# Two-layer conditioned transformer trunk: gated FFNs around a three-branch mixer

A Trainium2 kernel in Tile, and a series of changes to it. Each change is traced through the code, then its result is given.

The kernel runs two layers, each an FFN, a mixer with pooling, sparse attention and HGRN branches, and a second FFN, with adaptive modulation and normalization between them. Projection weights arrive by DMA in `rp`, are split into high and low F32R parts in `hp`, and `mm3` multiplies them in three matmuls into the four `pm` banks. Almost every activation is a 2 KiB tile of tag "w" in `wp`, which has 71 slots. Side work such as `ada`, `indexer`, `hgrn_head` and `attention` is written as generators, which `Pace` steps between the main matmuls by estimated engine clocks; `Pace` counts the four `pq` banks but no `wp` slots. The order in which the code is traced fixes the data dependencies and the order of first writes in a tag, and the scheduler inserts the semaphores.

## The inputs

The reference program's inputs, by name, type and shape:

~~~text
x: float32 [1, 512, 1024]
c: float32 [1, 1024]
w_ada: float32 [2, 1024, 9216]
b_ada: float32 [2, 9216]
ln_g: float32 [2, 3, 1024]
ln_b: float32 [2, 3, 1024]
ffn_w_in: float32 [2, 2, 1024, 5632]
ffn_w_out: float32 [2, 2, 2816, 1024]
mix_w_in: float32 [2, 1024, 6728]
pool_w: float32 [2, 4, 64, 64]
pool_scale: float32 [2, 256]
rel_bias: float32 [32, 4]
hgrn_lb: float32 [2, 512]
hgrn_norm_g: float32 [2, 512]
w_branch: float32 [2, 1024, 1024]
w_out: float32 [2, 1024, 1024]
~~~

## The kernel

This version passes the check below.

~~~python
import math
from contextlib import ExitStack
import numpy as np
import concourse.bass as bass
import concourse.tile as tile
from concourse import mybir
from concourse._compat import with_exitstack
F32 = mybir.dt.float32
F32R = mybir.dt.float32r
U8 = mybir.dt.uint8
AF = mybir.ActivationFunctionType
ALU = mybir.AluOpType
AX = mybir.AxisListType
P = 128
D = 1024
T = 512
DEPTH = 2
DFF = 2816
KT = D // P
NTOK = T // P
NFF = DFF // P
NH = 4
IH = 8
SLOTS = 71
ALPHA = (2 * DEPTH) ** 0.25
LN_EPS = 1e-5
RMS_EPS = 1e-6
KEY_MAX = 1.0 - 1e-6
IDX_SCALE = (64 ** -0.5) * (8 ** -0.5)
TOPK = 128
HALVES = (slice(0, 64), slice(64, 128))
ADA_EVERY = 17000.0
NEG = -1e30
FAR = -3.0e38
MARK = -3.4e38
BW = 640
C_A, C_Q, C_V, C_QI, C_KI, C_HQ, C_HF, C_HI, C_HG, C_G = 0, 256, 768, 1024, 1536, 1608, 2120, 2632, 3144, 3656
K_ID, K_CM, K_RS, K_RC, K_IW, K_SUM, K_OH = 0, 128, 640, 1152, 1184, 1186, 1314
K_MK = K_OH + BW
K_END = K_MK + P + 3 * 256
def shape_constants():
    k = np.zeros((P, K_END), np.float32)
    p = np.arange(P)
    k[:, K_ID:K_ID + P] = np.eye(P)
    k[:, K_SUM:K_SUM + P] = p[:, None] % 32 == p[None, :] % 32
    k[:, K_CM + 384:K_CM + 512] = np.where(p[None, :] <= p[:, None], 0.0, FAR)
    k[:, K_RS:K_RS + T] = (np.arange(T) % 8 != 0)[None, :]
    for g, w in enumerate((2, 4, 8, 16)):
        r = slice(64 * (g % 2), 64 * (g % 2) + 64)
        k[r, K_RC + 16 * (g // 2):K_RC + 16 * (g // 2) + 16] = 1.0 / np.minimum(np.arange(1, 17), w)
        k[r, K_IW + g // 2] = 1.0 / w
    dist = np.maximum(511 - np.arange(BW), 0)
    d32 = np.maximum(dist, 1).astype(np.float32)
    large = 16 + (np.log(d32 / np.float32(16)) / np.float32(np.log(128 / 16)) * np.float32(16)).astype(np.int32)
    bucket = np.where(dist < 16, dist, np.minimum(large, 31))
    k[bucket, K_OH + np.arange(BW)] = 1.0
    m = k[:, K_MK:]
    s, t = np.meshgrid(p, p, indexing="ij")
    m[:, :P] = (s // 8 == t // 8) & (s <= t)
    for n, w in enumerate((8, 16, 32)):
        right = p[(p // w) % 2 == 1]
        lv = (p[:, None] // (2 * w) == right[None, :] // (2 * w)) & ((p[:, None] // w) % 2 == 0)
        m[:, P + 256 * n:P + 256 * (n + 1)] = np.tile(lv, (1, 4))
    return k
class Task:
    def __init__(self, gen, t):
        self.gen, self.t, self.want, self.done = gen, t, None, False
class Pace:
    SLACK = {"V": 2500.0, "S": 2500.0, "G": 4000.0}
    MARGIN = 700.0
    def __init__(self, tc):
        self.tc = tc
        self.clk = {"PE": 0.0, "V": 0.0, "S": 0.0, "G": 0.0}
        self.tasks, self.cur, self.free, self.ticks = [], None, 4, 0
    def cost(self, e, op, n, f32):
        if e == "PE":
            return 147.0 if op == "transpose" else (4.0 * n if f32 else max(n, 256)) / 2.4
        if e == "V":
            return 65.0 + n / (1.92 if op in ("tensor_scalar", "tensor_copy") else 0.96)
        if e == "S":
            return 190.0 + n / 1.4
        return 90.0 + n * (1.0 if op == "tensor_scalar" else 2.2)
    def op(self, e, name, aps, f32, ins):
        n = max(math.prod(a.shape[1:]) for a in aps)
        t0 = self.cur.t if self.cur else self.clk["PE"]
        end = max(self.clk[e], t0) + self.cost(e, name, n, f32)
        self.clk[e] = end
        if self.cur:
            self.cur.t = end + 100.0
            if e == "PE":
                self.tc.keep_in_program_order(ins)
    def spawn(self, gen, delay=0.0):
        task = Task(gen, self.clk["PE"] + delay)
        self.tasks.append(task)
        return task
    def ready(self, task):
        if task.want == "PE":
            return self.clk["PE"] >= task.t + self.MARGIN
        if task.want == "bank":
            return self.free > 0
        if task.want is None:
            return True
        if task.want == "tick":
            return self.ticks > task.seen
        if callable(task.want):
            return task.want()
        return self.clk[task.want] <= self.clk["PE"] + self.SLACK[task.want]
    def step(self, task):
        self.cur = task
        try:
            task.want, task.seen = next(task.gen), self.ticks
        except StopIteration:
            task.done = True
            self.tasks.remove(task)
        self.cur = None
    def tick(self):
        if self.cur is None:
            self.ticks += 1
            for task in list(self.tasks):
                while not task.done and self.ready(task):
                    self.step(task)
    def join(self, *tasks):
        while not all(t.done for t in tasks):
            self.tick()
            if not all(t.done for t in tasks):
                self.clk["PE"] += 200.0
class Paced:
    def __init__(self, pace, eng, name):
        self.pace, self.eng, self.name = pace, eng, name
    def __getattr__(self, op):
        f = getattr(self.eng, op)
        def call(*a, **k):
            ins = f(*a, **k)
            if op != "dma_start":
                out = [k["out"] if "out" in k else a[0]]
                if self.name != "PE":
                    out += [v for v in (*a, *k.values()) if hasattr(v, "shape")]
                self.pace.op(self.name, op, out, self.name == "PE" and a[1].dtype == F32, ins)
            return ins
        return call
@with_exitstack
def kernel_body(
    ctx: ExitStack,
    tc: tile.TileContext,
    x: bass.AP,
    c: bass.AP,
    w_ada: bass.AP,
    b_ada: bass.AP,
    ln_g: bass.AP,
    ln_b: bass.AP,
    ffn_w_in: bass.AP,
    ffn_w_out: bass.AP,
    mix_w_in: bass.AP,
    pool_w: bass.AP,
    pool_scale: bass.AP,
    rel_bias: bass.AP,
    hgrn_lb: bass.AP,
    hgrn_norm_g: bass.AP,
    w_branch: bass.AP,
    w_out: bass.AP,
    consts: bass.AP,
    out: bass.AP,
):
    nc = tc.nc
    pace = Pace(tc)
    V, S, G, PE = (Paced(pace, e, n) for e, n in ((nc.vector, "V"), (nc.scalar, "S"), (nc.gpsimd, "G"), (nc.tensor, "PE")))
    cp = ctx.enter_context(tc.tile_pool(name="cp", bufs=1))
    wp = ctx.enter_context(tc.tile_pool(name="wp", bufs=SLOTS))
    rp = ctx.enter_context(tc.tile_pool(name="rp", bufs=2))
    hp = ctx.enter_context(tc.tile_pool(name="hp", bufs=3))
    sp = ctx.enter_context(tc.tile_pool(name="sp", bufs=8))
    ap = ctx.enter_context(tc.tile_pool(name="ap", bufs=2))
    mp = ctx.enter_context(tc.tile_pool(name="mp", bufs=2))
    pm = ctx.enter_context(tc.tile_pool(name="pm", bufs=4, space=bass.MemoryType.PSUM))
    pq = ctx.enter_context(tc.tile_pool(name="pq", bufs=4, space=bass.MemoryType.PSUM))
    dp = ctx.enter_context(tc.tile_pool(name="dp", bufs=1, space=bass.MemoryType.DRAM))
    def slot(name, dt=F32):
        return wp.tile([P, T], dt, name=name, tag="w")
    def bank(name):
        return pm.tile([P, 512], F32, name=name, tag="mm")
    def sbank(name):
        return pq.tile([P, 512], F32, name=name, tag="sm")
    def claim(name):
        while pace.free == 0:
            yield "bank"
        pace.free -= 1
        return sbank(name)
    def drop():
        pace.free += 1
    def small(w, name):
        return sp.tile([P, w], F32, name=name, tag="s%d" % w)
    kc = cp.tile([P, K_OH], F32, name="kc")
    nc.sync.dma_start(kc[:, 0:P], consts[:, 0:P])
    ident = kc[:, K_ID:K_ID + P]
    cm = kc[:, K_CM:K_CM + T]
    rs_mask = kc[:, K_RS:K_RS + T]
    mk = cp.tile([P, P + 768], U8, name="mk")
    ones = cp.tile([P, 1], F32, name="ones")
    V.memset(ones, 1.0)
    mhalf = cp.tile([P, 4], F32, name="mhalf")
    V.memset(mhalf, -0.5)
    def load_masks():
        nc.sync.dma_start(kc[:, P:K_OH], consts[:, P:K_OH])
        for o in (0, 448):
            mf = slot("mf")
            nc.sync.dma_start(mf[:, 0:448], consts[:, K_MK + o:K_MK + o + 448])
            G.tensor_copy(mk[:, o:o + 448], mf[:, 0:448])
    def rows_T(srcs, n, dst):
        r = slot("rows")
        o = 0
        for ap, m in srcs:
            nc.sync.dma_start(r[o:o + m, 0:P], ap)
            o += m
        ps = sbank("ps_rows")
        PE.transpose(ps[:, 0:n], r[0:n, 0:P], ident[0:n, 0:n])
        V.tensor_copy(dst, ps[:, 0:n])
    parT = cp.tile([P, 28], F32, name="parT")
    rows_T([(c.rearrange("o (r p) -> (o r) p", p=P), 8),
            (pool_scale.rearrange("l (r p) -> (l r) p", p=P), 4),
            (hgrn_norm_g.rearrange("l (r p) -> (l r) p", p=P), 8),
            (hgrn_lb.rearrange("l (r p) -> (l r) p", p=P), 8)], 28, parT)
    condT = cp.tile([P, 8], F32, name="condT")
    S.activation(condT, parT[:, 0:8], AF.Silu)
    psT, ngT, lbT = parT[:, 8:12], parT[:, 12:20], parT[:, 20:28]
    badaT = cp.tile([P, 144], F32, name="badaT")
    for l in range(DEPTH):
        rows_T([(b_ada[l:l + 1].rearrange("l (r p) -> (l r) p", p=P), 72)], 72, badaT[:, 72 * l:72 * l + 72])
    modT = {}
    def load_raw(src, k, w, name):
        r = rp.tile([P, k, w], F32, name=name, tag="raw")
        nc.sync.dma_start(r, src.rearrange("(k p) c -> p k c", p=P))
        return r
    def ada_chunk(l, j, q, red):
        acc = slot("ada_acc")
        c0 = j * 3072 + q * 512
        for kg in range(4):
            r = ap.tile([P, 2, 512], F32, name="ada_raw", tag="ada_raw")
            tc.keep_in_program_order(nc.sync.dma_start(r, w_ada[l, kg * 256:kg * 256 + 256, c0:c0 + 512].rearrange("(k p) c -> p k c", p=P)))
            for k in range(2):
                kk = kg * 2 + k
                yield "V"
                if kk == 0:
                    V.tensor_scalar(acc, r[:, k], condT[:, 0:1], None, op0=ALU.mult)
                else:
                    V.scalar_tensor_tensor(acc, r[:, k], condT[:, kk:kk + 1], acc, op0=ALU.mult, op1=ALU.add)
        tr = slot("ada_tr")
        V.transpose(tr, acc)
        yield "V"
        V.tensor_reduce(red, tr.rearrange("p (b c) -> p b c", c=32), axis=AX.X, op=ALU.add)
    def ada_sum(l, j, q0, n, red):
        if (l, j) not in modT:
            modT[l, j] = mp.tile([P, 24], F32, name="modT", tag="modT", bufs=4)
        pace.cur.t += 14000.0
        yield "PE"
        ps = yield from claim("ps_ada")
        PE.matmul(ps[:, 0:16 * n], kc[:, K_SUM:K_SUM + P], red[:, 0:16 * n], start=True, stop=True)
        o = (l * 3 + j) * 24 + q0 * 4
        sums = ps[:, 0:16 * n].rearrange("p (r g) -> p g r", g=4)
        for g in range(4):
            r = slice(32 * g, 32 * g + 32)
            V.tensor_tensor(modT[l, j][r, q0 * 4:(q0 + n) * 4], sums[r, g], badaT[r, o:o + 4 * n], op=ALU.add)
        drop()
    def gate_bc(l, j):
        g = small(8, "gt")
        V.tensor_scalar(g, modT[l, j][:, 16:24], 0.5, 0.5, op0=ALU.mult, op1=ALU.add)
        yield "PE"
        ps = yield from claim("ps_gt")
        PE.transpose(ps[0:8, 0:P], g, ident)
        row = mp.tile([8, P], F32, name="grow", tag="grow")
        S.activation(row, ps[0:8, 0:P], AF.Copy)
        drop()
        d = dp.tile([1, D], F32, name="gd_%d_%d" % (l, j))
        G.dma_start(d.rearrange("o (r p) -> (o r) p", p=P), row)
        gate_d[l, j] = d
    gate_d, ada_t, ada_at = {}, {}, [0.0]
    def ada(l, j, qs):
        red = mp.tile([P, 64], F32, name="red", tag="red")
        q0 = qs[0]
        for q in qs:
            yield lambda: pace.clk["PE"] >= ada_at[0]
            ada_at[0] = pace.clk["PE"] + ADA_EVERY
            yield from ada_chunk(l, j, q, red[:, (q - q0) * 16:(q - q0) * 16 + 16])
            if q in (3, 5):
                yield from ada_sum(l, j, q0, q + 1 - q0, red)
                q0 = 4
        yield from gate_bc(l, j)
    def bcast(row, name):
        res = []
        for h in range(2):
            b = slot(name)
            nc.sync.dma_start(b, row[:, h * 512:h * 512 + 512].broadcast_to([P, 512]))
            res.append(b)
        return res
    def split(src, shape):
        hi = hp.tile(shape, F32R, name="whi", tag="hi")
        lo = hp.tile(shape, F32R, name="wlo", tag="lo")
        S.activation(hi, src, AF.Copy)
        V.tensor_tensor(lo, src, hi.bitcast(F32), op=ALU.subtract)
        return hi, lo
    def split_slot(src, name):
        hi, lo = slot(name + "h", F32R), slot(name + "l", F32R)
        S.activation(hi, src, AF.Copy)
        V.tensor_tensor(lo, src, hi.bitcast(F32), op=ALU.subtract)
        return hi, lo
    def mm3(ps, st, mv, first, last):
        (sh, sl), (mh, ml) = st, mv
        PE.matmul(ps, sh, mh, start=first, stop=False)
        PE.matmul(ps, sh, ml, start=False, stop=False)
        PE.matmul(ps, sl, mh, start=False, stop=last)
        pace.tick()
    def proj_T(wt, xs, ps, k0=0, nk=KT, tok=slice(0, T)):
        for k in range(k0, k0 + nk):
            mm3(ps, (wt[0][:, k], wt[1][:, k]), (xs[k][0][:, tok], xs[k][1][:, tok]), k == k0, k == k0 + nk - 1)
    def once(f):
        got = []
        def get():
            if not got:
                got.append(f())
            return got[0]
        return get
    def col_units(Wd, c0, n, fns, w=256):
        for o in range(0, n, w):
            r = once(lambda o=o: load_raw(Wd[:, c0 + o:c0 + o + min(w, n - o)], KT, min(w, n - o), "raw"))
            for u in range(0, min(w, n - o), P):
                cw = min(P, n - o - u)
                yield (lambda r=r, u=u, cw=cw: split(r()[:, :, u:u + cw], [P, KT, cw])), fns[(o + u) // P]
    def row_units(pairs, nk, Wd, n, w, consume, tail=4):
        for dh in range(n):
            ps, held = [], []
            for k0 in range(0, nk, 4):
                kn = min(4, nk - k0)
                r = once(lambda k0=k0, kn=kn, dh=dh: load_raw(Wd[k0 * P:(k0 + kn) * P, dh * w:dh * w + w], kn, w, "raw_d"))
                for o in range(0, kn, 2):
                    def mm(wt, kb=k0 + o, dh=dh, ps=ps, held=held):
                        if not ps:
                            ps += [bank("ps_d") for _ in range(NTOK)]
                        held.append((kb, wt))
                        if nk - tail <= kb < nk - 2:
                            return
                        for t in range(NTOK):
                            tt = slice(t * P, t * P + P)
                            for kb_, (hi, lo) in held:
                                for i in range(2):
                                    ah, al = pairs[kb_ + i]
                                    mm3(ps[t][:, 0:w], (ah[:, tt], al[:, tt]), (hi[:, i], lo[:, i]), kb_ + i == 0, kb_ + i == nk - 1)
                            if kb == nk - 2:
                                consume(dh, t, ps[t])
                        held.clear()
                    yield (lambda r=r, o=o: split(r()[:, o:o + 2], [P, 2, w])), mm
    xt = [[None, None] for _ in range(NTOK)]
    def load_x():
        for t in range(NTOK):
            for h in range(2):
                xt[t][h] = slot("x")
                tc.keep_in_program_order(nc.sync.dma_start(xt[t][h], x[0, t * P:t * P + P, h * 512:h * 512 + 512]))
    modT[0, 0] = mp.tile([P, 24], F32, name="modT", tag="modT", bufs=4)
    gb0 = cp.tile([P, 16], F32, name="gb0")
    raw0 = {}
    def load_first(hf):
        for q in (2 + hf, hf):
            for k in range(KT):
                raw0[q, k] = slot("ada0")
                tc.keep_in_program_order(nc.sync.dma_start(raw0[q, k], w_ada[0, k * P:k * P + P, q * 512:q * 512 + 512]))
    def ada_first(hf):
        pa, pb = sbank("ps_ada"), sbank("ps_adb")
        accs = {}
        for n, q in ((0, 2 + hf), (1, hf)):
            acc = accs[q] = slot("ada_acc")
            for k in range(2, KT):
                tc.keep_in_program_order(
                    V.tensor_scalar(acc, raw0[q, k], condT[:, k:k + 1], None, op0=ALU.mult) if k == 2 else
                    V.scalar_tensor_tensor(acc, raw0[q, k], condT[:, k:k + 1], acc, op0=ALU.mult, op1=ALU.add))
            for m in range(4):
                o = 4 * n + m
                for k in range(2):
                    PE.matmul(pa[:, o:o + 1], raw0[q, k][:, m * P:m * P + P], condT[:, k:k + 1], start=(k == 0), stop=(k == 1))
        for n, q in ((0, 2 + hf), (1, hf)):
            part = small(4, "adap")
            tc.keep_in_program_order(V.tensor_tensor(part, pa[:, 4 * n:4 * n + 4], badaT[:, q * 4:q * 4 + 4], op=ALU.add))
            for m in range(4):
                PE.matmul(pb[:, 4 * n + m:4 * n + m + 1], accs[q][:, m * P:m * P + P], ones, start=True, stop=True)
            V.tensor_tensor(modT[0, 0][:, q * 4:q * 4 + 4], pb[:, 4 * n:4 * n + 4], part, op=ALU.add)
        mod = modT[0, 0]
        V.tensor_scalar(gb0[:, 4 * hf:4 * hf + 4], mod[:, 8 + 4 * hf:12 + 4 * hf], 1.0, None, op0=ALU.add)
        V.tensor_copy(gb0[:, 8 + 4 * hf:12 + 4 * hf], mod[:, 4 * hf:4 * hf + 4])
    load_first(0)
    lnT = cp.tile([P, 96], F32, name="lnT")
    omlb = cp.tile([P, 8], F32, name="omlb")
    def late_params():
        load_masks()
        rows_T([(ln_g.rearrange("l j (r p) -> (l j r) p", p=P), 48), (ln_b.rearrange("l j (r p) -> (l j r) p", p=P), 48)], 96, lnT)
        mx, e, sm = small(4, "lbm"), small(8, "lbe"), small(4, "lbs")
        V.tensor_tensor(mx, lbT[:, 0:4], lbT[:, 4:8], op=ALU.max)
        for l in range(DEPTH):
            V.tensor_tensor(e[:, 4 * l:4 * l + 4], lbT[:, 4 * l:4 * l + 4], mx, op=ALU.subtract)
        S.activation(e, e, AF.Exp)
        V.tensor_tensor(sm, e[:, 0:4], e[:, 4:8], op=ALU.add)
        V.reciprocal(sm, sm)
        for l in range(DEPTH):
            V.tensor_tensor(e[:, 4 * l:4 * l + 4], e[:, 4 * l:4 * l + 4], sm, op=ALU.mult)
        V.tensor_tensor(sm, e[:, 0:4], e[:, 4:8], op=ALU.add)
        V.tensor_tensor(omlb[:, 4:8], sm, e[:, 0:4], op=ALU.subtract)
        V.tensor_tensor(omlb[:, 0:4], e[:, 0:4], e[:, 0:4], op=ALU.subtract)
        V.tensor_scalar(omlb, omlb, -1.0, 1.0, op0=ALU.mult, op1=ALU.add)
    bias_r = dp.tile([NH, BW], F32, name="bias_r")
    bias_d = dp.tile([NH, P * BW], F32, name="bias_d")
    def make_bias():
        oh = [slot("oh"), slot("oh2")]
        nc.sync.dma_start(oh[0][0:32, :], consts[0:32, K_OH:K_OH + 512])
        nc.sync.dma_start(oh[1][0:32, 0:P], consts[0:32, K_OH + 512:K_OH + 640])
        rb = mp.tile([32, NH], F32, name="rb", tag="rb", bufs=1)
        nc.sync.dma_start(rb, rel_bias)
        pace.cur.t += 5000.0
        for n, (o, w) in enumerate(((0, 512), (512, 128))):
            yield "PE"
            ps = yield from claim("ps_rb")
            PE.matmul(ps[0:NH, 0:w], rb, oh[n][0:32, 0:w], start=True, stop=True)
            sb = slot("rbo")
            S.activation(sb[0:NH, 0:w], ps[0:NH, 0:w], AF.Copy)
            drop()
            nc.sync.dma_start(bias_r[:, o:o + w], sb[0:NH, 0:w])
        for h in range(NH):
            nc.sync.dma_start(bias_d[h].rearrange("(p f) -> p f", f=BW), bias_r[h:h + 1, :].broadcast_to([P, BW]))
    def prep_scales(l, j):
        gb = small(16, "gb")
        mod = modT[l, j]
        o = (l * 3 + j - 1) * 8
        V.scalar_tensor_tensor(gb[:, 0:8], mod[:, 8:16], 1.0, lnT[:, o:o + 8], op0=ALU.add, op1=ALU.mult)
        V.scalar_tensor_tensor(gb[:, 8:16], mod[:, 8:16], 1.0, lnT[:, 48 + o:56 + o], op0=ALU.add, op1=ALU.mult)
        V.tensor_tensor(gb[:, 8:16], gb[:, 8:16], mod[:, 0:8], op=ALU.add)
        return gb
    def prep_half(gb, xs, half, ks=range(KT)):
        for k2 in ks[::2]:
            yield "PE"
            ps = yield from claim("ps_x")
            t0 = pace.cur.t
            for k in (k2, k2 + 1):
                for t in range(2):
                    PE.transpose(ps[:, (k - k2) * 256 + t * P:(k - k2) * 256 + t * P + P],
                                 xt[2 * half + t][k // 4][:, (k % 4) * P:(k % 4) * P + P], ident)
            for k in (k2, k2 + 1):
                hm = mp.tile([P, 256], F32, name="hm", tag="hm", bufs=4)
                pv = ps[:, (k - k2) * 256:(k - k2) * 256 + 256]
                if k % 2:
                    S.activation(hm, pv, AF.Identity, scale=gb[:, k:k + 1], bias=gb[:, 8 + k:9 + k])
                else:
                    V.tensor_scalar(hm, pv, gb[:, k:k + 1], gb[:, 8 + k:9 + k], op0=ALU.mult, op1=ALU.add)
                hh, ll = (a[:, half * 256:half * 256 + 256] for a in xs[k])
                S.activation(hh, hm, AF.Copy)
                V.tensor_tensor(ll, hm, hh.bitcast(F32), op=ALU.subtract)
            drop()
            pace.cur.t = t0
    nxt = {}
    def begin_next(l, j, half):
        l, j = (l, j + 1) if j < 2 else (l + 1, 0)
        if l == DEPTH:
            return
        if half == 0:
            if (l, j) in ada_t:
                pace.join(ada_t[l, j])
            xs = [(slot("xh", F32R), slot("xl", F32R)) for _ in range(KT)]
            nxt[l, j] = [xs, prep_scales(l, j)]
        xs, gb = nxt[l, j][0:2]
        nxt[l, j].append(pace.spawn(prep_half(gb, xs, half), max(0.0, max(pace.clk["V"], pace.clk["G"]) - pace.clk["PE"])))
    def entry(l, j, xs, units, evict):
        ws, pss = [], []
        def first(wt, i):
            if i == 0:
                xs.extend(nxt[l, j][0])
                pace.join(nxt[l, j][2])
            ws.append(wt)
            pss.append(bank("ps_e"))
            m = wt[0].shape[2]
            proj_T(wt, xs, pss[i][0:m, 0:256], tok=slice(0, 256))
            if i == len(units) - 1:
                pace.join(nxt[l, j][3])
                for n, w in enumerate(ws):
                    m = w[0].shape[2]
                    proj_T(w, xs, pss[n][0:m, 256:512], tok=slice(256, 512))
                    evict(n, pss[n])
                affine(l if j else l - 1, j - 1 if j else 2)
        for i, (sp_, _) in enumerate(units):
            yield sp_, (lambda wt, i=i: first(wt, i))
    def entry0(xs, units, evict):
        ada_first(0)
        ws, pss = [units[0][0]()], [bank("ps_e") for _ in units]
        load_x()
        ws.append(units[1][0]())
        load_first(1)
        xs.extend((slot("xh", F32R), slot("xl", F32R)) for _ in range(KT))
        for ks in (range(0, 4), range(4, KT)):
            if ks[0]:
                ada_first(1)
            for half in range(2):
                pace.join(pace.spawn(prep_half(gb0, xs, half, ks)))
            if ks[0]:
                late_params()
            else:
                ws.append(units[2][0]())
            for n, w in enumerate(ws):
                for k in ks:
                    mm3(pss[n], (w[0][:, k], w[1][:, k]), xs[k], k == 0, k == KT - 1)
                if ks[0]:
                    evict(n, pss[n])
    def affine(l, j):
        gr = bcast(ln_g[l, j:j + 1], "lng")
        br = bcast(ln_b[l, j:j + 1], "lnb")
        for t in range(NTOK):
            for h in range(2):
                G.tensor_tensor(xt[t][h], xt[t][h], gr[h], op=ALU.mult)
                G.tensor_tensor(xt[t][h], xt[t][h], br[h], op=ALU.add)
    def finish(t, mv, rstd, gr, br):
        nb = small(1, "nb")
        V.scalar_tensor_tensor(nb, mv[:, 0:1], -1.0, rstd, op0=ALU.mult, op1=ALU.mult)
        a, b = xt[t]
        S.activation(b, b, AF.Identity, scale=rstd, bias=nb)
        G.tensor_tensor(b, b, gr[1], op=ALU.mult)
        V.scalar_tensor_tensor(a, a, mv[:, 0:1], gr[0], op0=ALU.subtract, op1=ALU.mult)
        V.scalar_tensor_tensor(a, a, rstd, br[0], op0=ALU.mult, op1=ALU.add)
        (V if t == NTOK - 1 else G).tensor_tensor(b, b, br[1], op=ALU.add)
        for h in range(2):
            nc.sync.dma_start(out[0, t * P:t * P + P, h * 512:h * 512 + 512], xt[t][h])
    def residual_norm(l, j):
        stats, gate, fin = {}, [], []
        final = l == DEPTH - 1 and j == 2
        def consume(dh, t, ps):
            if not gate:
                gate.extend(bcast(gate_d.pop((l, j)), "gate"))
            if t not in stats:
                stats[t] = mp.tile([P, 2, 6], F32, name="stats", tag="stats", bufs=4)
                if final and not fin:
                    fin.extend((bcast(ln_g[l, j:j + 1], "lng"), bcast(ln_b[l, j:j + 1], "lnb")))
            tmp = slot("tmp")
            V.tensor_tensor(tmp, ps, gate[dh], op=ALU.mult)
            V.scalar_tensor_tensor(xt[t][dh], xt[t][dh], ALPHA, tmp, op0=ALU.mult, op1=ALU.add)
            V.bn_stats(out=stats[t][:, dh, :], in_=xt[t][dh])
            if dh == 1:
                mv = small(2, "mv")
                V.bn_aggr(out=mv, in_=stats[t])
                rstd = small(1, "rstd")
                G.tensor_scalar(rstd, mv[:, 1:2], LN_EPS, None, op0=ALU.add)
                G.tensor_tensor(rstd, rstd, mhalf[:, 0:1], op=ALU.pow)
                if final:
                    finish(t, mv, rstd, *fin)
                    return
                for h in range(2):
                    V.tensor_scalar(xt[t][h], xt[t][h], mv[:, 0:1], rstd, op0=ALU.subtract, op1=ALU.mult)
                if t % 2:
                    begin_next(l, j, t // 2)
        return consume
    def ffn(l, f, background):
        j = 2 * f
        xs, hT, gate_ps = [], [], {}
        W1, W2 = ffn_w_in[l, f], ffn_w_out[l, f]
        def evict(n, ps):
            if n == 0:
                background()
            if n % 2 == 0:
                gate_ps[n // 2] = ps
                return
            s = slot("s")
            S.activation(s, gate_ps.pop(n // 2), AF.Silu)
            V.tensor_tensor(s, s, ps, op=ALU.mult)
            hT.append(split_slot(s, "h"))
        def run(n):
            def mm(wt):
                ps = bank("ps_f")
                proj_T(wt, xs, ps)
                evict(n, ps)
            return mm
        units = []
        for i in range(0, NFF, 2):
            g = list(col_units(W1, i * P, 256, (run(2 * i), run(2 * i + 2))))
            u = list(col_units(W1, DFF + i * P, 256, (run(2 * i + 1), run(2 * i + 3))))
            units += [g[0], u[0], g[1], u[1]]
        if l + j:
            yield from entry(l, j, xs, units[0:3], evict)
        else:
            entry0(xs, units[0:3], evict)
        yield from units[3:]
        yield from row_units(hT, NFF, W2, 2, 512, residual_norm(l, j), 6 if l == DEPTH - 1 and f else 4)
    def mixer(l):
        xs = []
        W = mix_w_in[l]
        st = {}
        kiT, qiT, qkT, iv, hq, ya, yb, yc = [], [], [], [], {}, [], [], []
        tasks = {}
        def run(fn):
            def mm(wt):
                ps = bank("ps_m")
                m = wt[0].shape[2]
                proj_T(wt, xs, ps[0:m])
                fn(ps)
            return mm
        def take_ki(ps):
            wi, kh, kl = slot("wi"), slot("kih", F32R), slot("kil", F32R)
            S.activation(wi[64:72], ps[64:72], AF.Copy)
            for r in HALVES:
                S.activation(kh[r], ps[0:64], AF.Copy)
            for r in HALVES:
                V.tensor_tensor(kl[r], ps[0:64], kh[0:64].bitcast(F32), op=ALU.subtract)
            kiT.extend((wi, kh, kl))
            st["wiN"] = mp.tile([P, NTOK, IH], F32, name="wiN", tag="wiN")
        def take_qi(ps):
            for o, r in enumerate(HALVES):
                q = slot("qiT", F32R)
                S.activation(q[r], ps[r], AF.Copy)
                V.tensor_tensor(q[HALVES[1 - o]], ps[r], q[r].bitcast(F32), op=ALU.subtract)
                qiT.append(q)
            if len(qiT) == IH:
                tasks["idx"] = pace.spawn(indexer(st, *kiT, qiT), 600.0)
        def take_qk(n, ps):
            q = slot("qkT")
            S.activation(q, ps, AF.Copy, scale=0.125 if n < 2 else 1.0)
            qkT.append(q)
        def take_v(dh, t, ps):
            if t == 0:
                st["v"] = [slot("vN"), slot("vN2")]
            S.activation(st["v"][t // 2][:, (t % 2) * 256:(t % 2) * 256 + 256], ps[:, 0:256], AF.Copy)
        def take_i(dh, t, ps):
            v = slot("iv")
            S.activation(v, ps, AF.Copy)
            iv.append(v)
        def take_h(kind, h, ps):
            o = slot("hproj")
            S.activation(o, ps, AF.Sigmoid if kind == "f" else AF.Silu, scale=-1.0 if kind == "f" else 1.0)
            hq[kind, h] = o
            if kind == "f":
                tasks[h] = pace.spawn(hgrn_head(l, h, hq["q", h], o, hq["g", h], iv, yc), 600.0)
        def take_a(g2, ps):
            a = slot("a")
            S.activation(a, ps, AF.Copy)
            tasks["a", g2] = pace.spawn(pool_branch(l, g2, a, ya), 600.0)
            if g2 == 1:
                tasks["att"] = pace.spawn(attention(l, qkT, st, tasks["idx"], yb))
        gates = {}
        def take_g(d, b, ps):
            g = slot("gate")
            S.activation(g, ps, AF.Tanh, scale=0.5)
            gates[d, b] = g
        merged, ys = [], []
        def branch(d):
            def mm(wt):
                if not ys:
                    pace.join(*tasks.values())
                    ys.extend(ya + yb + [y for _, y in sorted(yc, key=lambda y: y[0])])
                m = None
                for b, (k0, nk) in enumerate(((0, 2), (2, 2), (4, 4))):
                    ps = bank("ps_br")
                    proj_T(wt, ys, ps, k0=k0, nk=nk)
                    g = gates.pop((d, b))
                    V.scalar_tensor_tensor(g, g, 1.0, ps, op0=ALU.add, op1=ALU.mult)
                    if m is not None:
                        G.tensor_tensor(g, g, m, op=ALU.add)
                    m = g
                merged.append(split_slot(m, "mg"))
            return mm
        def gate_units(i):
            for b in range(3):
                yield from col_units(W, C_G + b * D + i * 256, 256,
                                     [run(lambda ps, d=2 * i + o, b=b: take_g(d, b, ps)) for o in range(2)])
        first = list(col_units(W, C_KI, 72, [None])) + list(col_units(W, C_QI, 512, [run(take_qi)] * 4))
        yield from entry(l, 1, xs, first[0:3], lambda n, ps: take_ki(ps) if n == 0 else take_qi(ps))
        yield from first[3:]
        yield from col_units(W, C_Q, 512, [run(lambda ps, n=n: take_qk(n, ps)) for n in range(4)])
        yield from row_units(xs, KT, W[:, C_V:C_V + 256], 1, 256, take_v)
        yield from row_units(xs, KT, W[:, C_HI:C_HI + 512], 1, 512, take_i)
        for h2 in range(2):
            for kind, base in (("q", C_HQ), ("g", C_HG), ("f", C_HF)):
                yield from col_units(W, base + h2 * 256, 256,
                                     [run(lambda ps, kind=kind, h=2 * h2 + o: take_h(kind, h, ps)) for o in range(2)])
        yield from col_units(W, C_A, 256, [run(lambda ps, g2=g2: take_a(g2, ps)) for g2 in range(2)])
        yield from gate_units(0)
        yield from gate_units(1)
        for i in range(4):
            yield from col_units(w_branch[l], i * 256, 256, [branch(2 * i), branch(2 * i + 1)])
            if i + 2 < 4:
                yield from gate_units(i + 2)
        yield from row_units(merged, KT, w_out[l], 2, 512, residual_norm(l, 1))
    def indexer(st, wi, kh, kl, qiT):
        t0 = pace.cur.t
        yield "PE"
        ps = yield from claim("ps_wi")
        for t in range(NTOK):
            PE.transpose(ps[:, t * IH:t * IH + IH], wi[64:72, t * P:t * P + P], ident[64:72, 64:72])
        V.tensor_scalar(st["wiN"].rearrange("p t h -> p (t h)"), ps[:, 0:NTOK * IH], IDX_SCALE, None, op0=ALU.mult)
        drop()
        sel = st["sel"] = [slot("sel") for _ in range(NTOK)]
        V.tensor_scalar(sel[0][:, 0:P], cm[:, T - P:T], 0.0, NEG, op0=ALU.is_lt, op1=ALU.mult)
        for b in range(1, NTOK):
            w = (b + 1) * P
            sc = sel[b]
            for h in range(IH):
                hs = HALVES[h % 2]
                pace.cur.t = t0
                yield "V"
                yield "PE"
                ps = yield from claim("ps_sc")
                PE.matmul(ps[:, 0:w], qiT[h][:, b * P:b * P + P], kh[:, 0:w], start=True, stop=False)
                PE.matmul(ps[:, 0:w], qiT[h][hs, b * P:b * P + P], kl[hs, 0:w], start=False, stop=True)
                r = slot("relu")
                S.activation(r[:, 0:w], ps[:, 0:w], AF.Relu)
                drop()
                V.scalar_tensor_tensor(sc[:, 0:w], r[:, 0:w], st["wiN"][:, b, h:h + 1], cm[:, T - w:T] if h == 0 else sc[:, 0:w],
                                       op0=ALU.mult, op1=ALU.add)
        for r in range(TOPK // 8):
            for b in range(1, NTOK):
                w = (b + 1) * P
                yield "V"
                m8 = small(8, "m8")
                V.max(out=m8, in_=sel[b][:, 0:w])
                V.match_replace(out=sel[b][:, 0:w], in_to_replace=m8, in_values=sel[b][:, 0:w], imm_value=MARK)
        for b in range(1, NTOK):
            w = (b + 1) * P
            V.tensor_scalar(sel[b][:, 0:w], sel[b][:, 0:w], MARK, NEG, op0=ALU.is_gt, op1=ALU.mult)
    def hgrn_head(l, h, qf, sg, sgate, iv, yc):
        om = omlb[:, 4 * l + h:4 * l + h + 1]
        A = slot("lf")
        yield "V"
        V.tensor_scalar(A, sg, om, KEY_MAX, op0=ALU.mult, op1=ALU.min)
        S.activation(A, A, AF.Ln, scale=-1.0, bias=1.0)
        key = sg
        G.tensor_scalar(key, sg, om, None, op0=ALU.mult)
        yield "V"
        V.tensor_tensor_scan(A, rs_mask, A, 0.0, op0=ALU.mult, op1=ALU.add)
        A3 = A.rearrange("p (b e) -> p b e", e=8)
        Eq, Ek, Pd, Sd = slot("Eq"), slot("Ek"), slot("Pd"), slot("Sd")
        bc = [P, T // 8, 8]
        G.tensor_tensor(Eq.rearrange("p (b e) -> p b e", e=8), A3, A3[:, :, 3:4].broadcast_to(bc), op=ALU.subtract)
        S.activation(Ek, Eq, AF.Exp, scale=-1.0)
        S.activation(Eq, Eq, AF.Exp)
        yield "V"
        V.tensor_tensor(Eq, Eq, qf, op=ALU.mult)
        V.tensor_tensor(Ek, Ek, key, op=ALU.mult)
        G.tensor_tensor(Sd.rearrange("p (b e) -> p b e", e=8), A3[:, :, 7:8].broadcast_to(bc), A3, op=ALU.subtract)
        S.activation(Sd, Sd, AF.Exp)
        S.activation(Pd, A, AF.Exp)
        sT = slot("sT")
        G.memset(sT, 0.0)
        yield "PE"
        ps = yield from claim("ps_b")
        for c in range(4):
            cs = slice(c * P, c * P + P)
            PE.matmul(ps[:, cs], Ek[:, cs], Eq[:, cs], start=True, stop=True)
        s4 = sT.rearrange("p (c t) -> p c t", c=4)
        V.copy_predicated(s4, mk[:, 0:P].rearrange("p (o t) -> p o t", o=1).broadcast_to([P, 4, P]), ps.rearrange("p (c t) -> p c t", c=4))
        drop()
        def halves(a, m):
            return a.rearrange("p (b two m) -> p b two m", two=2, m=m)
        for n, m in enumerate((8, 16, 32, 64)):
            yield "V"
            kk, qq = slot("kk"), slot("qq")
            V.tensor_tensor(kk, key, Sd, op=ALU.mult)
            nb = T // (2 * m)
            q3 = qq[:, 0:256].rearrange("p (b m) -> p b m", m=m)
            V.tensor_tensor(q3, halves(qf, m)[:, :, 1, :], halves(Pd, m)[:, :, 1, :], op=ALU.mult)
            Ph, Sh = halves(Pd, m), halves(Sd, m)
            G.tensor_tensor(Sh[:, :, 0, :], Sh[:, :, 0, :], Ph[:, :, 1, m - 1:m].broadcast_to([P, nb, m]), op=ALU.mult)
            G.tensor_tensor(Ph[:, :, 1, :], Ph[:, :, 1, :], Ph[:, :, 0, m - 1:m].broadcast_to([P, nb, m]), op=ALU.mult)
            yield "PE"
            ps = yield from claim("ps_l")
            for c in range(4):
                sw = P if m < 64 else 64
                PE.matmul(ps[0:sw, c * 64:c * 64 + 64], kk[:, c * P:c * P + sw], qq[:, c * 64:c * 64 + 64], start=True, stop=True)
            src = ps[:, 0:256].rearrange("p (b m) -> p b m", m=m)
            dst = halves(sT, m)[:, :, 1, :]
            if m < 64:
                V.copy_predicated(dst, mk[:, P + 256 * n:P + 256 * n + 256].rearrange("p (b m) -> p b m", m=m), src)
            else:
                V.tensor_copy(dst[0:64], src[0:64])
            drop()
        yield "V"
        kS, qP = slot("kS"), slot("qP")
        V.tensor_tensor(kS[:, 0:384], key[:, 0:384], Sd[:, 0:384], op=ALU.mult)
        V.tensor_tensor(qP[:, 128:512], qf[:, 128:512], Pd[:, 128:512], op=ALU.mult)
        yield "PE"
        ps = yield from claim("ps_kt")
        for c in range(3):
            PE.transpose(ps[:, c * P:c * P + P], kS[:, c * P:c * P + P], ident)
        kT = slot("kT")
        S.activation(kT[:, 0:384], ps[:, 0:384], AF.Copy)
        drop()
        yield "PE"
        ps = yield from claim("ps_st")
        hv = slice(h * P, h * P + P)
        for c in range(3):
            PE.matmul(ps[:, c * P:c * P + P], kT[:, c * P:c * P + P], iv[c][:, hv], start=True, stop=True)
        st = slot("st")
        V.tensor_copy(st[:, 0:P], ps[:, 0:P])
        for c in (1, 2):
            V.scalar_tensor_tensor(st[:, c * P:c * P + P], st[:, c * P - P:c * P], Pd[:, c * P + 127:c * P + 128],
                                   ps[:, c * P:c * P + P], op0=ALU.mult, op1=ALU.add)
        drop()
        yield "PE"
        po = yield from claim("ps_o")
        for c in range(4):
            cs = slice(c * P, c * P + P)
            PE.matmul(po[:, cs], sT[:, cs], iv[c][:, hv], start=True, stop=(c == 0))
            if c:
                PE.matmul(po[:, cs], qP[:, cs], st[:, c * P - P:c * P], start=False, stop=True)
        sq = slot("sq")
        S.activation(sq, po, AF.Square)
        ss = small(4, "ss")
        V.tensor_reduce(ss, sq.rearrange("p (c v) -> p c v", c=4), axis=AX.X, op=ALU.add)
        G.tensor_scalar(ss, ss, 1.0 / P, RMS_EPS, op0=ALU.mult, op1=ALU.add)
        G.tensor_tensor(ss, ss, mhalf, op=ALU.pow)
        on = slot("on")
        V.tensor_tensor(on.rearrange("p (c v) -> p c v", c=4), po.rearrange("p (c v) -> p c v", c=4),
                        ss.rearrange("p (c o) -> p c o", o=1).broadcast_to([P, 4, P]), op=ALU.mult)
        drop()
        yield "PE"
        ps = yield from claim("ps_y")
        for c in range(4):
            PE.transpose(ps[:, c * P:c * P + P], on[:, c * P:c * P + P], ident)
        y = slot("y")
        V.scalar_tensor_tensor(y, ps, ngT[:, 4 * l + h:4 * l + h + 1], sgate, op0=ALU.mult, op1=ALU.mult)
        drop()
        yc.append((h, split_slot(y, "yc")))
    def pool_branch(l, g2, a, ya):
        s = a
        for sh in (1, 2, 4, 8)[:2 + 2 * g2]:
            yield "G"
            last = sh == (2, 8)[g2]
            r = slice(64, 128) if last else slice(0, 128)
            s2 = slot("asum")
            if last:
                G.tensor_copy(s2[0:64], s[0:64])
            G.tensor_copy(s2[r, 0:sh], s[r, 0:sh])
            G.tensor_tensor(s2[r, sh:T], s[r, sh:T], s[r, 0:T - sh], op=ALU.add)
            s = s2
        d = slot("d")
        yield "V"
        V.tensor_tensor(d[:, 0:16], s[:, 0:16], kc[:, K_RC + 16 * g2:K_RC + 16 * g2 + 16], op=ALU.mult)
        V.tensor_tensor(d[:, 0:16], d[:, 0:16], a[:, 0:16], op=ALU.subtract)
        V.scalar_tensor_tensor(d[:, 16:T], s[:, 16:T], kc[:, K_IW + g2:K_IW + g2 + 1], a[:, 16:T], op0=ALU.mult, op1=ALU.subtract)
        pw = mp.tile([P, P], F32, name="pw", tag="pw")
        G.memset(pw, 0.0)
        for o in range(2):
            nc.sync.dma_start(pw[64 * o:64 * o + 64, 64 * o:64 * o + 64], pool_w[l, 2 * g2 + o])
        pace.cur.t += 3000.0
        yield "PE"
        pp = yield from claim("ps_pool")
        PE.matmul(pp, pw, d, start=True, stop=True)
        y = slot("yap")
        S.activation(y, pp, AF.Copy, scale=psT[:, 2 * l + g2:2 * l + g2 + 1])
        drop()
        ya.append(split_slot(y, "ya"))
    def attention(l, qkT, st, idx, yb):
        yield lambda: idx.done
        t0 = max(pace.clk["V"], pace.clk["PE"]) + 500.0
        sel, vN = st["sel"], st["v"]
        bt = []
        for h in range(NH):
            b = slot("bt")
            nc.sync.dma_start(b, bias_d[h][127:127 + P * (BW - 1)].rearrange("(p f) -> p f", f=BW - 1)[:, 0:512])
            bt.append(b)
        yt = [slot("yb"), slot("yb2")]
        def block(b):
            pace.cur.t = t0
            w = (b + 1) * P
            po = yield from claim("ps_ao")
            sums = small(4, "sums")
            for h in range(NH):
                hs = slice((h % 2) * 64, (h % 2) * 64 + 64)
                yield "G"
                lg = slot("lg")
                G.tensor_tensor(lg[:, 0:w], bt[h][:, T - w:T], sel[b][:, 0:w], op=ALU.add)
                yield "V"
                yield "PE"
                ps = yield from claim("ps_at")
                PE.matmul(ps[:, 0:w], qkT[h // 2][hs, b * P:b * P + P], qkT[2 + h // 2][hs, 0:w], start=True, stop=True)
                mx = small(1, "amx")
                V.tensor_tensor_reduce(lg[:, 0:w], ps[:, 0:w], lg[:, 0:w], 1.0, -3.4e38, ALU.add, ALU.max, accum_out=mx)
                drop()
                V.tensor_scalar(mx, mx, -1.0, None, op0=ALU.mult)
                S.activation(lg[:, 0:w], lg[:, 0:w], AF.Exp, bias=mx, accum_out=sums[:, h:h + 1])
                yield "PE"
                pt = yield from claim("ps_pt")
                for jj in range(b + 1):
                    PE.transpose(pt[:, jj * P:jj * P + P], lg[:, jj * P:jj * P + P], ident)
                pT = slot("pT")
                S.activation(pT[:, 0:w], pt[:, 0:w], AF.Copy)
                drop()
                yield "PE"
                for jj in range(b + 1):
                    PE.matmul(po[:, h * 64:h * 64 + 64], pT[:, jj * P:jj * P + P],
                              vN[jj // 2][:, (jj % 2) * 256 + h * 64:(jj % 2) * 256 + h * 64 + 64], start=(jj == 0), stop=(jj == b))
            V.reciprocal(sums, sums)
            on = slot("aon")
            V.tensor_tensor(on[:, 0:256].rearrange("p (h e) -> p h e", h=4), po[:, 0:256].rearrange("p (h e) -> p h e", h=4),
                            sums.rearrange("p (h o) -> p h o", o=1).broadcast_to([P, 4, 64]), op=ALU.mult)
            drop()
            yield "PE"
            pt = yield from claim("ps_ot")
            for h2 in range(2):
                PE.transpose(pt[:, h2 * P:h2 * P + P], on[:, h2 * P:h2 * P + P], ident)
            for h2 in range(2):
                S.activation(yt[h2][:, b * P:b * P + P], pt[:, h2 * P:h2 * P + P], AF.Copy)
            drop()
        pair = []
        for b in range(NTOK):
            pair.append(pace.spawn(block(b)))
            yield lambda: sum(not p.done for p in pair) < 2
        yield lambda: all(p.done for p in pair)
        yb.extend(split_slot(yt[h2], "yb") for h2 in range(2))
    def background(l, f):
        def go():
            if f == 0:
                def chain():
                    if l == 0:
                        yield from ada(0, 0, (4, 5))
                        yield from make_bias()
                    yield from ada(l, 1, range(6))
                ada_t[l, 1] = pace.spawn(chain())
                def after():
                    yield lambda: ada_t[l, 1].done
                    yield from ada(l, 2, range(6))
                ada_t[l, 2] = pace.spawn(after())
            elif l + 1 < DEPTH:
                ada_t[l + 1, 0] = pace.spawn(ada(l + 1, 0, range(6)))
        return go
    def trunk():
        for l in range(DEPTH):
            yield from ffn(l, 0, background(l, 0))
            yield from mixer(l)
            yield from ffn(l, 1, background(l, 1))
    held = None
    for sp_, mm in trunk():
        wt = sp_() if sp_ else None
        if held:
            held[1](held[0])
        held = (wt, mm)
    held[1](held[0])
_INS = ['x', 'c', 'w_ada', 'b_ada', 'ln_g', 'ln_b', 'ffn_w_in', 'ffn_w_out', 'mix_w_in', 'pool_w', 'pool_scale',
        'rel_bias', 'hgrn_lb', 'hgrn_norm_g', 'w_branch', 'w_out']
_OUTS = [((1, 512, 1024), 'float32')]
def kernel(**inputs):
    import concourse.bacc as _bacc
    from concourse.bass_utils import run_bass_kernel_spmd as _run
    nc = _bacc.Bacc("TRN2", target_bir_lowering=False, num_devices=1)
    arrays, args = {}, []
    for name in _INS:
        arrays[f"in_{name}_dram"] = np.ascontiguousarray(inputs[name])
    arrays["in_consts_dram"] = shape_constants()
    for name, a in arrays.items():
        args.append(nc.dram_tensor(name, a.shape, mybir.dt.from_np(a.dtype), kind="ExternalInput").ap())
    for i, (shape, dtype) in enumerate(_OUTS):
        dt = mybir.dt.from_np(np.dtype(dtype))
        args.append(nc.dram_tensor(f"out_{i}_dram", shape, dt, kind="ExternalOutput").ap())
    with tile.TileContext(nc) as tc:
        kernel_body(tc, *args)
    r = _run(nc, [arrays], core_ids=[0])
    got = tuple(r.results[0][f"out_{i}_dram"] for i in range(len(_OUTS)))
    return got[0]
~~~

## The check

Each version is built for the chip and then run in the instruction-level simulator with its race detector on. The run must end, and the outputs must be finite and agree with the reference within bounds. A version can fail by a data race (a PSUM bank conflict among them), a semaphore race, a deadlock, NaN or inf, wrong values, a read of memory that it has not written, or a refusal by the build. The simulator fills memory that was never written with NaN and refuses most reads of bytes that still belong to an earlier tile. Tile gives a tile its slot at its first write; tiles of one tag take their slots in the order in which the code first writes them, while other ready work may be reordered; a deadlock over slots is found when the kernel is built.

## Change 1, to the kernel above

~~~diff
--- before.py
+++ after.py
@@ -402,7 +402,6 @@
         V.tensor_tensor(omlb[:, 4:8], sm, e[:, 0:4], op=ALU.subtract)
         V.tensor_tensor(omlb[:, 0:4], e[:, 0:4], e[:, 0:4], op=ALU.subtract)
         V.tensor_scalar(omlb, omlb, -1.0, 1.0, op0=ALU.mult, op1=ALU.add)
-    bias_r = dp.tile([NH, BW], F32, name="bias_r")
     bias_d = dp.tile([NH, P * BW], F32, name="bias_d")
     def make_bias():
         oh = [slot("oh"), slot("oh2")]
@@ -411,16 +410,18 @@
         rb = mp.tile([32, NH], F32, name="rb", tag="rb", bufs=1)
         nc.sync.dma_start(rb, rel_bias)
         pace.cur.t += 5000.0
-        for n, (o, w) in enumerate(((0, 512), (512, 128))):
-            yield "PE"
-            ps = yield from claim("ps_rb")
-            PE.matmul(ps[0:NH, 0:w], rb, oh[n][0:32, 0:w], start=True, stop=True)
-            sb = slot("rbo")
-            S.activation(sb[0:NH, 0:w], ps[0:NH, 0:w], AF.Copy)
-            drop()
-            nc.sync.dma_start(bias_r[:, o:o + w], sb[0:NH, 0:w])
         for h in range(NH):
-            nc.sync.dma_start(bias_d[h].rearrange("(p f) -> p f", f=BW), bias_r[h:h + 1, :].broadcast_to([P, BW]))
+            lt = slot("rbb")
+            V.tensor_copy(lt[0:32, 0:P], rb[:, h:h + 1].broadcast_to([32, P]))
+            dst = bias_d[h].rearrange("(p f) -> p f", f=BW)
+            for n, (o, w) in enumerate(((0, 512), (512, 128))):
+                yield "PE"
+                ps = yield from claim("ps_rb")
+                PE.matmul(ps[:, 0:w], lt[0:32, 0:P], oh[n][0:32, 0:w], start=True, stop=True)
+                sb = slot("rbo")
+                S.activation(sb[:, 0:w], ps[:, 0:w], AF.Copy)
+                drop()
+                G.dma_start(dst[:, o:o + w], sb[:, 0:w])
     def prep_scales(l, j):
         gb = small(16, "gb")
         mod = modT[l, j]
~~~

The change drops `bias_r` and builds each head's bias rows on all 128 partitions with a matmul from a broadcast `lt`, writing `bias_d` in two column pieces through `G.dma_start`. Two things are to be checked: whether `attention`'s skewed read of `bias_d` is ordered after both pieces of its head, and whether the `wp` slots held by `oh` and `lt` across the yields close no cycle of waits.

Head `h` is stored by two copies, `G.dma_start(dst[:, o:o + w], sb[:, 0:w])`, covering columns 0–511 and 512–639 of all 128 rows. `attention` reads element 127 + 639p + f, which is row p, columns 127 − p to 638 − p, so it touches both pieces. `make_bias` runs inside `ada_t[0, 1]`, and `begin_next(0, 0, 0)` executes `pace.join(ada_t[l, j])` before the mixer's first matmul is traced. Both stores therefore precede the read of `bias_d`, and the scheduler makes that read wait for their completion.

Across a yield `make_bias` holds two `oh` tiles and one `lt`; `sb` is a fourth, dead after its store. No `ada_chunk` is live beside it: the others are in the same chain or wait for it. During the last pair's projections `wp` holds 8 `x`, 16 `xs` and 42 `hT` tiles: with four, 70. At the preceding eviction 8 + 16 + 40, three for `s` and its split, and all four here give 71. At the last eviction `xs` has no reader left. No first write needs a 72nd slot, so none waits on a later reader.

Verdict: it passes the check.

Result: the version passed the check.

## Change 2, to the kernel above

~~~diff
--- before.py
+++ after.py
@@ -169,7 +169,6 @@
     rp = ctx.enter_context(tc.tile_pool(name="rp", bufs=2))
     hp = ctx.enter_context(tc.tile_pool(name="hp", bufs=3))
     sp = ctx.enter_context(tc.tile_pool(name="sp", bufs=8))
-    ap = ctx.enter_context(tc.tile_pool(name="ap", bufs=2))
     mp = ctx.enter_context(tc.tile_pool(name="mp", bufs=2))
     pm = ctx.enter_context(tc.tile_pool(name="pm", bufs=4, space=bass.MemoryType.PSUM))
     pq = ctx.enter_context(tc.tile_pool(name="pq", bufs=4, space=bass.MemoryType.PSUM))
@@ -233,16 +232,23 @@
     def ada_chunk(l, j, q, red):
         acc = slot("ada_acc")
         c0 = j * 3072 + q * 512
-        for kg in range(4):
-            r = ap.tile([P, 2, 512], F32, name="ada_raw", tag="ada_raw")
-            tc.keep_in_program_order(nc.sync.dma_start(r, w_ada[l, kg * 256:kg * 256 + 256, c0:c0 + 512].rearrange("(k p) c -> p k c", p=P)))
-            for k in range(2):
-                kk = kg * 2 + k
-                yield "V"
-                if kk == 0:
-                    V.tensor_scalar(acc, r[:, k], condT[:, 0:1], None, op0=ALU.mult)
-                else:
-                    V.scalar_tensor_tensor(acc, r[:, k], condT[:, kk:kk + 1], acc, op0=ALU.mult, op1=ALU.add)
+        raw = []
+        def load():
+            k = len(raw)
+            if k < KT:
+                raw.append(slot("ada_raw"))
+                tc.keep_in_program_order(nc.sync.dma_start(raw[k], w_ada[l, k * P:k * P + P, c0:c0 + 512]))
+        for k in range(3):
+            load()
+        t = pace.clk["PE"] + 3000.0
+        yield lambda: pace.clk["PE"] >= t
+        for k in range(KT):
+            load()
+            yield "V"
+            if k == 0:
+                V.tensor_scalar(acc, raw[k], condT[:, 0:1], None, op0=ALU.mult)
+            else:
+                V.scalar_tensor_tensor(acc, raw[k], condT[:, k:k + 1], acc, op0=ALU.mult, op1=ALU.add)
         tr = slot("ada_tr")
         V.transpose(tr, acc)
         yield "V"
@@ -583,7 +589,7 @@
         xs = []
         W = mix_w_in[l]
         st = {}
-        kiT, qiT, qkT, iv, hq, ya, yb, yc = [], [], [], [], {}, [], [], []
+        kiT, qiT, qT, kT, iv, hq, ya, yb, yc = [], [], [], [], [], {}, [], [], []
         tasks = {}
         def run(fn):
             def mm(wt):
@@ -610,9 +616,20 @@
             if len(qiT) == IH:
                 tasks["idx"] = pace.spawn(indexer(st, *kiT, qiT), 600.0)
         def take_qk(n, ps):
-            q = slot("qkT")
-            S.activation(q, ps, AF.Copy, scale=0.125 if n < 2 else 1.0)
-            qkT.append(q)
+            if n < 2:
+                for o, r in enumerate(HALVES):
+                    q = slot("qT", F32R)
+                    S.activation(q[r], ps[r], AF.Copy, scale=0.125)
+                    V.scalar_tensor_tensor(q[HALVES[1 - o]], ps[r], 0.125, q[r].bitcast(F32), op0=ALU.mult, op1=ALU.subtract)
+                    qT.append(q)
+                return
+            kl = slot("kl", F32R)
+            for r in HALVES:
+                kh = slot("kh", F32R)
+                for r2 in HALVES:
+                    S.activation(kh[r2], ps[r], AF.Copy)
+                V.tensor_tensor(kl[r], ps[r], kh[r].bitcast(F32), op=ALU.subtract)
+                kT.append((kh, kl))
         def take_v(dh, t, ps):
             if t == 0:
                 st["v"] = [slot("vN"), slot("vN2")]
@@ -632,7 +649,7 @@
             S.activation(a, ps, AF.Copy)
             tasks["a", g2] = pace.spawn(pool_branch(l, g2, a, ya), 600.0)
             if g2 == 1:
-                tasks["att"] = pace.spawn(attention(l, qkT, st, tasks["idx"], yb))
+                tasks["att"] = pace.spawn(attention(l, qT, kT, st, tasks["idx"], yb))
         gates = {}
         def take_g(d, b, ps):
             g = slot("gate")
@@ -662,13 +679,13 @@
         first = list(col_units(W, C_KI, 72, [None])) + list(col_units(W, C_QI, 512, [run(take_qi)] * 4))
         yield from entry(l, 1, xs, first[0:3], lambda n, ps: take_ki(ps) if n == 0 else take_qi(ps))
         yield from first[3:]
-        yield from col_units(W, C_Q, 512, [run(lambda ps, n=n: take_qk(n, ps)) for n in range(4)])
-        yield from row_units(xs, KT, W[:, C_V:C_V + 256], 1, 256, take_v)
         yield from row_units(xs, KT, W[:, C_HI:C_HI + 512], 1, 512, take_i)
         for h2 in range(2):
             for kind, base in (("q", C_HQ), ("g", C_HG), ("f", C_HF)):
                 yield from col_units(W, base + h2 * 256, 256,
                                      [run(lambda ps, kind=kind, h=2 * h2 + o: take_h(kind, h, ps)) for o in range(2)])
+        yield from col_units(W, C_Q, 512, [run(lambda ps, n=n: take_qk(n, ps)) for n in range(4)])
+        yield from row_units(xs, KT, W[:, C_V:C_V + 256], 1, 256, take_v)
         yield from col_units(W, C_A, 256, [run(lambda ps, g2=g2: take_a(g2, ps)) for g2 in range(2)])
         yield from gate_units(0)
         yield from gate_units(1)
@@ -845,7 +862,7 @@
         S.activation(y, pp, AF.Copy, scale=psT[:, 2 * l + g2:2 * l + g2 + 1])
         drop()
         ya.append(split_slot(y, "ya"))
-    def attention(l, qkT, st, idx, yb):
+    def attention(l, qT, kT, st, idx, yb):
         yield lambda: idx.done
         t0 = max(pace.clk["V"], pace.clk["PE"]) + 500.0
         sel, vN = st["sel"], st["v"]
@@ -861,14 +878,15 @@
             po = yield from claim("ps_ao")
             sums = small(4, "sums")
             for h in range(NH):
-                hs = slice((h % 2) * 64, (h % 2) * 64 + 64)
+                hs = HALVES[h % 2]
                 yield "G"
                 lg = slot("lg")
                 G.tensor_tensor(lg[:, 0:w], bt[h][:, T - w:T], sel[b][:, 0:w], op=ALU.add)
                 yield "V"
                 yield "PE"
                 ps = yield from claim("ps_at")
-                PE.matmul(ps[:, 0:w], qkT[h // 2][hs, b * P:b * P + P], qkT[2 + h // 2][hs, 0:w], start=True, stop=True)
+                PE.matmul(ps[:, 0:w], qT[h][:, b * P:b * P + P], kT[h][0][:, 0:w], start=True, stop=False)
+                PE.matmul(ps[:, 0:w], qT[h][hs, b * P:b * P + P], kT[h][1][hs, 0:w], start=False, stop=True)
                 mx = small(1, "amx")
                 V.tensor_tensor_reduce(lg[:, 0:w], ps[:, 0:w], lg[:, 0:w], 1.0, -3.4e38, ALU.add, ALU.max, accum_out=mx)
                 drop()
~~~

The change loads `ada_raw` tiles ahead into `wp` instead of `ap`, splits attention's queries and keys into F32R parts, and moves their projections after the HGRN ones. Two things are to be checked: whether 71 `wp` slots let every first write find a slot while `raw` tiles are held, and whether the two score matmuls pair the halves of `qT[h]` and `kT[h]` correctly.

Once the moved C_Q and C_V projections are traced, `wp` holds 16 `xs`, 8 `x`, 4 `iv`, 12 `hproj`, 4 `sel`, 4 `qT`, 4 `kh`, 2 `kl` and 2 V tiles: 56, even with no `ada_raw` live. `tick` serves tasks in spawning order, so the indexer's 16 × 3 × 2 top-k operations on V go before the heads, and all four heads are unfinished. Each keeps `Pd`, `Sd`, `sT`: 68. One stands before its `ps_b` matmul with `Eq`, `Ek`: 70. Another writes `kk`: 71. Its `qq` finds no slot.

`kk` is freed by the `ps_l` matmul, which reads `qq`. `Eq` and `Ek` need the `ps_b` matmul, whose bank of tag "sm" is likely first written behind that of `ps_l`. `xs` needs the C_A and gate matmuls; their four `pm` banks fill, because evicting them first-writes `a` or `gate`, behind `qq` in tag "w". `attention`, which would read `sel`, `qT`, `kT` and V, also needs later slots. The circle is closed.

The halves do pair: `qT[h]` holds the high part in `hs` and the low part opposite, `kT[h][0]` the high key in both halves, `kT[h][1]` the low key in `hs`.

Verdict: it deadlocks.

Result: the version deadlocked.

~~~text
DeadlockException: Deadlock detected!
Tile pw_14200 (needed by I-14201, InstMemset from kernel.py::133) is waiting for a slot of tag 'pw' (without tag= or offset=, a tile's tag is its name) of pool 'mp' (bufs=2); all of that tag's slots are held by pw_4994, pw_5117.
[cut]
~~~

## Change 3, to the kernel above

This one passes the check and is taken as given; later changes start from it.

~~~diff
--- before.py
+++ after.py
@@ -583,7 +583,7 @@
         xs = []
         W = mix_w_in[l]
         st = {}
-        kiT, qiT, qkT, iv, hq, ya, yb, yc = [], [], [], [], {}, [], [], []
+        kiT, qiT, qT, kT, iv, hq, ya, yb, yc = [], [], [], [], [], {}, [], [], []
         tasks = {}
         def run(fn):
             def mm(wt):
@@ -610,9 +610,20 @@
             if len(qiT) == IH:
                 tasks["idx"] = pace.spawn(indexer(st, *kiT, qiT), 600.0)
         def take_qk(n, ps):
-            q = slot("qkT")
-            S.activation(q, ps, AF.Copy, scale=0.125 if n < 2 else 1.0)
-            qkT.append(q)
+            if n < 2:
+                for o, r in enumerate(HALVES):
+                    q = slot("qT", F32R)
+                    S.activation(q[r], ps[r], AF.Copy, scale=0.125)
+                    V.scalar_tensor_tensor(q[HALVES[1 - o]], ps[r], 0.125, q[r].bitcast(F32), op0=ALU.mult, op1=ALU.subtract)
+                    qT.append(q)
+                return
+            kl = slot("kl", F32R)
+            for r in HALVES:
+                kh = slot("kh", F32R)
+                for r2 in HALVES:
+                    S.activation(kh[r2], ps[r], AF.Copy)
+                V.tensor_tensor(kl[r], ps[r], kh[r].bitcast(F32), op=ALU.subtract)
+                kT.append((kh, kl))
         def take_v(dh, t, ps):
             if t == 0:
                 st["v"] = [slot("vN"), slot("vN2")]
@@ -632,7 +643,7 @@
             S.activation(a, ps, AF.Copy)
             tasks["a", g2] = pace.spawn(pool_branch(l, g2, a, ya), 600.0)
             if g2 == 1:
-                tasks["att"] = pace.spawn(attention(l, qkT, st, tasks["idx"], yb))
+                tasks["att"] = pace.spawn(attention(l, qT, kT, st, tasks["idx"], yb))
         gates = {}
         def take_g(d, b, ps):
             g = slot("gate")
@@ -669,6 +680,8 @@
             for kind, base in (("q", C_HQ), ("g", C_HG), ("f", C_HF)):
                 yield from col_units(W, base + h2 * 256, 256,
                                      [run(lambda ps, kind=kind, h=2 * h2 + o: take_h(kind, h, ps)) for o in range(2)])
+        yield from col_units(W, C_Q, 512, [run(lambda ps, n=n: take_qk(n, ps)) for n in range(4)])
+        yield from row_units(xs, KT, W[:, C_V:C_V + 256], 1, 256, take_v)
         yield from col_units(W, C_A, 256, [run(lambda ps, g2=g2: take_a(g2, ps)) for g2 in range(2)])
         yield from gate_units(0)
         yield from gate_units(1)
@@ -845,7 +858,7 @@
         S.activation(y, pp, AF.Copy, scale=psT[:, 2 * l + g2:2 * l + g2 + 1])
         drop()
         ya.append(split_slot(y, "ya"))
-    def attention(l, qkT, st, idx, yb):
+    def attention(l, qT, kT, st, idx, yb):
         yield lambda: idx.done
         t0 = max(pace.clk["V"], pace.clk["PE"]) + 500.0
         sel, vN = st["sel"], st["v"]
@@ -861,14 +874,15 @@
             po = yield from claim("ps_ao")
             sums = small(4, "sums")
             for h in range(NH):
-                hs = slice((h % 2) * 64, (h % 2) * 64 + 64)
+                hs = HALVES[h % 2]
                 yield "G"
                 lg = slot("lg")
                 G.tensor_tensor(lg[:, 0:w], bt[h][:, T - w:T], sel[b][:, 0:w], op=ALU.add)
                 yield "V"
                 yield "PE"
                 ps = yield from claim("ps_at")
-                PE.matmul(ps[:, 0:w], qkT[h // 2][hs, b * P:b * P + P], qkT[2 + h // 2][hs, 0:w], start=True, stop=True)
+                PE.matmul(ps[:, 0:w], qT[h][:, b * P:b * P + P], kT[h][0][:, 0:w], start=True, stop=False)
+                PE.matmul(ps[:, 0:w], qT[h][hs, b * P:b * P + P], kT[h][1][hs, 0:w], start=False, stop=True)
                 mx = small(1, "amx")
                 V.tensor_tensor_reduce(lg[:, 0:w], ps[:, 0:w], lg[:, 0:w], 1.0, -3.4e38, ALU.add, ALU.max, accum_out=mx)
                 drop()
~~~

## Change 4, on top of change 3

~~~diff
--- before.py
+++ after.py
@@ -21,7 +21,7 @@
 NFF = DFF // P
 NH = 4
 IH = 8
-SLOTS = 71
+SLOTS = 75
 ALPHA = (2 * DEPTH) ** 0.25
 LN_EPS = 1e-5
 RMS_EPS = 1e-6
@@ -673,8 +673,6 @@
         first = list(col_units(W, C_KI, 72, [None])) + list(col_units(W, C_QI, 512, [run(take_qi)] * 4))
         yield from entry(l, 1, xs, first[0:3], lambda n, ps: take_ki(ps) if n == 0 else take_qi(ps))
         yield from first[3:]
-        yield from col_units(W, C_Q, 512, [run(lambda ps, n=n: take_qk(n, ps)) for n in range(4)])
-        yield from row_units(xs, KT, W[:, C_V:C_V + 256], 1, 256, take_v)
         yield from row_units(xs, KT, W[:, C_HI:C_HI + 512], 1, 512, take_i)
         for h2 in range(2):
             for kind, base in (("q", C_HQ), ("g", C_HG), ("f", C_HF)):
~~~

The change removes the earlier run of the query, key and value projections, keeping the one after the HGRN projections, and raises `SLOTS` from 71 to 75. Two things are to be checked: whether `qT`, `kT` and `st["v"]` are complete before `attention` reads them, and whether `wp` at 75 slots fits in an SBUF partition beside `cp`, `rp`, `hp`, `sp`, `ap` and `mp`.

The one remaining C_Q run calls `take_qk` for n = 0 to 3: n = 0 and 1 append four `qT` tiles, n = 2 and 3 append four `kT` pairs. `take_v` then fills both tiles of `st["v"]` for t = 0 to 3. These units stand before `col_units(W, C_A, 256`, and `take_a` spawns `attention` only at `g2 == 1`. The trunk loop runs units in order, so all three are complete before `attention` reads them.

SBUF pools are charged per partition, each tile padded to 32 bytes. `wp` takes 75 × 2 = 150 KiB, `rp` 2 × 8 = 16, `hp` 2 tags × 3 × 4 = 24, `ap` 2 × 4 = 8, `sp` 8 × 192 bytes = 1.5, and `cp` 7456 bytes, about 7.3. That is 206.8 KiB before `mp`.

`mp` needs 4096 bytes for `hm`, 1024 for `pw`, 1024 for `grow`, 512 for `red` and 928 for `modT`, `stats`, `wiN` and `rb`: 7584, about 7.4 KiB. The Trainium skill's page "SBUF — State Buffer" leaves about 208 KiB usable of 224. The sum is 214.2 KiB, so `mp`, the last SBUF pool declared, meets little more than 1 KiB of free space and cannot be placed.

Verdict: the build refuses it.

Result: the version was refused by the build.

~~~text
ValueError: Not enough space for pool "mp" with 7.40625 kb per partition, max_allocated=0 in MemoryType.SB. There was 1.0625 kb per partition left
  Pool allocated at kernel.py:173
  line 963, in kernel: kernel_body(tc, *args)
~~~
